# A change to a kernel

A Trainium2 kernel in Tile. Each change is traced through the code before it is run; then its result is given, and at the end why.

## The inputs

From the reference program:

~~~python
D_MODEL = 1024
BATCH = 1
SEQ = 256
DEPTH = 1
CHUNK = 64
SB_BLOCK = 128
SB_HEADS = 8
SB_HEAD_DIM = 64
SB_WIDTH = SB_HEADS * SB_HEAD_DIM
RET_HEADS = 8
RET_QK_DIM = 64
RET_V_DIM = 128
RET_QK_WIDTH = RET_HEADS * RET_QK_DIM
RET_V_WIDTH = RET_HEADS * RET_V_DIM
IN_COLS = 3 * SB_WIDTH + 2 * RET_QK_WIDTH + 2 * RET_V_WIDTH
N_BRANCHES = 2
ROPE_BASE = 10000.0
N_GROUPS = 4
EXPERTS_PER_GROUP = 4
N_EXPERTS = N_GROUPS * EXPERTS_PER_GROUP
TOP_K_IN_GROUP = 2
D_FF_EXPERT = 512
EPS = 1e-6
DEPTH_2 = 2
CTX_LEN = 256
GRID_W = 64
HEAD_DIM = 64
N_MOD = 9
D_FF = 2816
NEG_INF = -1e30
NA_HEADS = 4
NA_WIN_H_MAX = 8
NA_WIN_W = 16
NA_QCB = 16
NA_KCB = 32
NA_WIDTH = NA_HEADS * HEAD_DIM
POOL_WINDOWS = (2, 4, 8, 16)
POOL_GROUPS = 4
POOL_WIDTH = 256
POOL_GC = POOL_WIDTH // POOL_GROUPS
GQA_Q_HEADS = 8
GQA_KV_HEADS = 2
GQA_GROUP = GQA_Q_HEADS // GQA_KV_HEADS
GQA_QB = 128
GQA_Q_WIDTH = GQA_Q_HEADS * HEAD_DIM
GQA_KV_WIDTH = GQA_KV_HEADS * HEAD_DIM
ROPE_THETA = 10000.0
def setup_inputs(seed=0):
    out = dict(first_inputs(seed))
    for name, value in second_inputs(seed + 1).items():
        if name != "x":
            out[name + "_2"] = value
    return out
def setup_inputs(seed=0):
    import zlib
    import numpy as np
    out = dict(_drawn_inputs(seed))
    spreads = {}
    factors = {'b_gate': 4.472,
     'ret_norm_g': 8.0,
     'b_group_router': 8.0,
     'b_expert_router': 4.138,
     'norm_final_g': 2.752,
     'na_rpb_2': 21.489,
     'q_norm_g_2': 8.0,
     'k_norm_g_2': 8.0,
     'norm_ffn_g': 2.675}
    for name, (base, spread) in spreads.items():
        noise = np.random.default_rng([zlib.crc32(name.encode()), seed]).standard_normal(out[name].shape)
        drawn = base * np.exp(spread * noise) if base else spread * noise
        out[name] = __import__('jax').numpy.asarray(drawn.astype(out[name].dtype))
    for name, factor in factors.items():
        out[name] = (out[name] * factor).astype(out[name].dtype)
    return out
~~~

## The kernel

This version passes the check below. Parts that the changes do not touch are left out, as marked.

~~~python
from contextlib import ExitStack
import numpy as np
import concourse.bass as bass
import concourse.tile as tile
from concourse import mybir
F32 = mybir.dt.float32
F32R = mybir.dt.float32r
I32 = mybir.dt.int32
AF = mybir.ActivationFunctionType
ALU = mybir.AluOpType
AX = mybir.AxisListType
PSUM = bass.MemoryType.PSUM
D = 1024
KD = 8
S = 256
T2 = 512
# ... lines 17 to 22 stand in the diff
    "norm_ffn_g", "w_group_router", "b_group_router", "w_expert_router", "b_expert_router",
    "w_exp_gate", "w_exp_up", "w_exp_down", "norm_final_g", "c_2", "ctx_2", "c_ctx_2", "w_ada_2",
    "b_ada_2", "norm_g_2", "ffn1_up_2", "ffn1_down_2", "ffn2_up_2", "ffn2_down_2", "w_in_2",
    "w_out_2", "na_rpb_2", "pool_w_2", "pool_scale_2", "q_norm_g_2", "k_norm_g_2", "final_g_2",
]
def shape_constants():
    f4 = np.float32
# ... lines 30 to 70 left out
        same = (s_ // 64) == (t_ // 64)
# ... lines 72 to 75 left out
    pc = np.zeros((128, 2, 256), f4)
    for j in range(2):
        for m in range(128):
# ... lines 79 to 81 left out
            pc[m, j] = (1.0 / (hi - lo)).astype(f4)
    qc = 63 - p % 64
    kc = np.arange(64)
    c0 = np.clip(qc - 8, 0, 48)
    ok = (kc[None, :] >= c0[:, None]) & (kc[None, :] < c0[:, None] + 16)
# ... lines 87 to 92 left out
    before = (p[:, None] < p[None, :]).astype(f4)
# ... lines 94 to 97 left out
    c["k_pool"] = pc.reshape(128, 512)
# ... lines 99 to 104 left out
    slot = np.tile(np.arange(64, dtype=f4), (128, 1))
# ... lines 106 to 112 left out
def vec_rows(inputs):
    rows = []
    for name, n in VECS:
# ... lines 116 to 118 left out
        rows.append(a.reshape(n, 128))
    return np.ascontiguousarray(np.concatenate(rows, axis=0))
class Stop(Exception):
    pass
def body(tc, I, out, probe=None):
    with ExitStack() as ctx:
        try:
            Builder(tc, I, out, ctx, probe).run()
        except Stop:
            pass
def weave(main, side, n):
    for _ in main:
        for _ in range(n):
            if next(side, None) is None:
                break
    for _ in side:
        pass
def blend(main, side, n):
    due = 0.0
    for _ in main:
        due += n
        while due >= 1.0:
            next(side, None)
            due -= 1.0
    for _ in side:
        pass
class Builder:
    def __init__(self, tc, I, out, ctx, probe):
        self.tc, self.I, self.out, self.ctx, self.probe = tc, I, out, ctx, probe
        self.nc = tc.nc
        self.const = self.pool("const", 1)
        self.raw = self.pool("raw", 3)
# ... lines 151 to 157 stand in the diff
        return self.tc.tile_pool(name=name, bufs=bufs, reuse_waits="tile")
    def mm(self, name="mm"):
        return self.ps.tile([128, 512], F32, tag="mm", name=name, bufs=4)
    def a2(self, name="a2"):
        return self.ps.tile([128, 2, 512], F32, tag="a2", name=name, bufs=2)
    def s512(self, name="sc"):
        return self.scr.tile([128, 512], F32, tag="s", name=name)
    def small(self, shape, name, dt=F32):
        return self.scr.tile(shape, dt, tag="sm_" + name, name=name, bufs=2)
    def dump(self, name, ap):
        if self.probe and name == self.probe[0]:
            self.nc.sync.dma_start(self.probe[1], ap)
            raise Stop
    def rawtile(self):
        p = self.raw
# ... lines 173 to 179 stand in the diff
        v = self.rawtile()[:, :k * cols].rearrange("p (k c) -> p k c", c=cols)
        self.nc.sync.dma_start(v, src)
        return v
    def rows(self, w, r0, k, c0, cols):
        return self.load(w[r0:r0 + 128 * k, c0:c0 + cols].rearrange("(k p) c -> p k c", p=128), k, cols)
    def split_w(self, v):
        k, cols = v.shape[1], v.shape[2]
        r = lambda t: t[:, :k * cols].rearrange("p (k c) -> p k c", c=cols)
        wh = r(self.wsp.tile([128, 1024], F32R, tag="wh", name="wh"))
        wl = r(self.wsp.tile([128, 1024], F32R, tag="wl", name="wl"))
        self.nc.scalar.activation(wh, v, AF.Copy)
        self.nc.vector.tensor_tensor(wl, v, wh.bitcast(F32), ALU.subtract)
        return wh, wl
    def split_a(self, hi, lo, src):
        self.nc.scalar.activation(hi, src, AF.Copy)
        self.nc.vector.tensor_tensor(lo, src, hi.bitcast(F32), ALU.subtract)
    def gemm(self, o, w, act, after=lambda k: None, ks=None):
        wH, wL = w
        n = wH.shape[1]
        mm = self.nc.tensor.matmul
        for k in ks or range(n):
            aH, aL = act(k)
            mm(o, wH[:, k, :], aH, start=(k == 0), stop=False)
            mm(o, wH[:, k, :], aL, start=False, stop=False)
            mm(o, wL[:, k, :], aH, start=False, stop=(k == n - 1))
            after(k)
    def first(self, todo, vs):
        part = lambda v: slice(v * S, (v + 1) * S)
        for w, o in todo:
            self.gemm(o[:, part(vs[0])], w, self.xact(part(vs[0])), lambda k: k % 4 == 3 and self.advance())
        self.settle()
        for v in vs[1:]:
            sl = part(v)
            some = [(w, o[:, sl]) for w, o in todo if sl.stop <= o.shape[-1]]
            for k in range(4):
                for w, o in some:
                    self.gemm(o, w, self.xact(sl), ks=(k,))
            for w, o in some:
                self.gemm(o, w, self.xact(sl), ks=range(4, KD))
    def xact(self, sl):
        return lambda k: (self.xH[:, k, sl], self.xL[:, k, sl])
    def proj(self, w, r0, k, c0, ntile, act, n, cons):
        for c in range(0, ntile, 2):
            v = self.rows(w, r0, k, c0 + c * 128, 256)
            for i in range(2):
                wt = self.split_w(v[:, :, i * 128:(i + 1) * 128])
                p = self.mm("pj")[:, :n]
                self.gemm(p, wt, act)
                cons(c + i, p)
                yield True
# ... lines 230 to 260 left out
    def apply(self, v, rb, A, B, js=range(KD)):
        nc = self.nc
        sl = slice(v * S, (v + 1) * S)
        for j in js:
            t = self.s512("xt")[:, :S]
            nc.vector.scalar_tensor_tensor(t, self.h[:, j, sl], A(j), rb, ALU.mult, ALU.mult)
            hi, lo = self.xH[:, j, sl], self.xL[:, j, sl]
            if B is None:
                self.split_a(hi, lo, t)
# ... lines 270 to 272 left out
    def square(self, v, i, sq):
        nc = self.nc
        t = self.s512("sq")
        hs = self.h[:, 2 * i:2 * i + 2, v * S:(v + 1) * S]
        nc.scalar.activation(t.rearrange("p (j t) -> p j t", j=2), hs, AF.Square)
        if sq and i < 3:
            a = self.s512("sqa")
            nc.gpsimd.tensor_tensor(a, sq.pop(), t, ALU.add)
            t = a
        sq.append(t)
    def normed(self, l, n, v, sq):
        r = self.rstd(sq)
        for _ in range(3):
            yield True
        rb = self.spread(r, "rb")
        yield True
        for i in range(4):
            self.apply(v, rb, lambda j: self.amod[:, l, n, j, v:v + 1],
                       lambda j: self.mods[:, l, 3 * n * 8 + j, v:v + 1], js=(2 * i, 2 * i + 1))
            yield True
    def nps(self, name):
        return self.a2(name)[:, 0, :] if self.norm_a2 else self.mm(name)
    def advance(self, n=1):
        for _ in range(n):
            if next(self.pending, None) is None:
                break
    def settle(self):
        for _ in self.pending:
            pass
    def setup(self):
        nc, I = self.nc, self.I
# ... lines 304 to 307 left out
        self.ident, self.ones, self.tri, self.perm1, self.perm2, self.flip, self.before = (
            sqc[:, i * 128:(i + 1) * 128] for i in range(7))
        self.h = C.tile([128, KD, T2], F32, name="h")
        self.xH = C.tile([128, KD, T2], F32R, name="xH")
        self.xL = C.tile([128, KD, T2], F32R, name="xL")
# ... lines 313 to 315 left out
        for t in range(2):
            for q in range(2):
                nc.scalar.activation(self.s512("xsq"), xs[t][q], AF.Square, accum_out=ss[:, t, q:q + 1])
# ... lines 319 to 323 left out
        self.slot, self.sel, self.unit = k[:, 70:134], k[:, 134:146], k[:, 146:209]
        self.sT = C.tile([128, KD, 64], F32, name="sT")
        nc.vector.memset(self.sT, 0.0)
        self.wr = C.tile([128, KD, 20], F32, name="wr")
# ... lines 328 to 330 left out
        nc.gpsimd.tensor_tensor(self.wr, self.wr, f[:, :, None].to_broadcast([128, KD, 20]), ALU.mult)
        self.br = C.tile([128, 20], F32, name="br")
        for ap, c0, n in ((I["b_group_router"], 0, 4), (I["b_expert_router"], 4, 16)):
            nc.gpsimd.dma_start(self.br[:, c0:c0 + n],
                                bass.AP(tensor=ap.tensor, offset=ap.offset, ap=[[0, 128], [1, n]]))
        self.fin2 = C.tile([128, KD, 2], F32, name="fin2")
# ... lines 337 to 340 left out
        self.amod = C.tile([128, 2, 3, KD, 2], F32, name="amod")
        self.gmod = C.tile([128, 2, 3, KD, 2], F32, name="gmod")
    def first_norm(self, xs, ss):
# ... lines 344 to 348 left out
        dg = self.s512("xdg")
# ... lines 350 to 366 left out
    def token_tiles(self, src):
        xs = [[self.s512("xt") for q in range(2)] for t in range(2)]
# ... lines 369 to 372 left out
    def turn_tokens(self, xs, c0):
        nc = self.nc
        for t in range(2):
            for q in range(2):
# ... lines 377 to 380 left out
                nc.vector.tensor_copy(self.h[:, q * 4:q * 4 + 4, c0 + t * 128:c0 + (t + 1) * 128],
                                      p.rearrange("p (j t) -> p j t", j=4))
    def vector_rows(self):
        nc, I = self.nc, self.I
        rows = self.s512("vrows")[:, :128]
        nc.scalar.dma_start(rows, I["vec_rows"])
        brow = self.s512("brow")[:72, :256].rearrange("p (l c) -> p l c", l=2)
        nc.scalar.dma_start(brow, I["b_ada_2"].rearrange("l (r c) -> r l c", c=128))
        return rows, brow
    def vectors(self, rows, brow):
        nc, I, C = self.nc, self.I, self.const
# ... lines 392 to 397 left out
        nc.tensor.transpose(p[:, :128], rows, self.ident)
# ... lines 399 to 407 left out
    def ada(self, l, n, on_vector):
        V, mm = self.nc.vector, self.nc.tensor.matmul
        ps = self.mm("ada_ps")
# ... lines 411 to 419 left out
        for u in range(6):
# ... lines 421 to 423 left out
            for kh in range(2):
                w = self.rows(self.I["w_ada_2"][l], kh * 512, 4, c * 512, 512)
                for g in range(4):
                    k = kh * 4 + g
                    if on_vector:
# ... lines 429 to 435 left out
                        yield True
# ... lines 437 to 439 left out
                if not on_vector:
                    yield True
            if on_vector:
                late.append((acc, u))
                flush(1)
                yield True
        flush(0)
        yield True
        sb = self.s512("ada_s")
        V.tensor_copy(sb, ps)
        yield True
# ... lines 451 to 460 left out
                self.vec("ng", (l * 3 + n) * 8, 8), ALU.add, ALU.mult)
        V.tensor_scalar(self.gmod[:, l, n], self.mods[:, l, (3 * n + 2) * 8:(3 * n + 3) * 8, :],
                        1.0 if n == 1 else 0.5, None, ALU.mult)
        yield True
    def adas(self, *lns):
        for l, n in lns:
# ... lines 467 to 473 stand in the diff
        full = slice(0, N)
        half = lambda v: slice(v * S, (v + 1) * S)
        with self.sub("hid", 8) as hp, self.sub("rawf", 4) as self.raw_more, \
                self.sub("acc", 2) as self.acc:
# ... lines 478 to 483 stand in the diff
                    vb = self.rows(up, 0, KD, NFF * 128 + c0, 256)
                    todo = []
                    for i in range(2):
                        cs = slice(i * 128, (i + 1) * 128)
                        p = self.a2("pab")
                        todo.append((self.split_w(va[:, :, cs]), p[:, 0, :]))
                        todo.append((self.split_w(vb[:, :, cs]), p[:, 1, :]))
                        if pi == 0 and c == 0 and i == 0 and len(vs) == 2:
                            continue
                        if len(todo) == 4:
                            self.first(todo, vs)
                        else:
                            for w, o in todo:
                                self.gemm(o[:, full], w, self.xact(full))
                        for z in range(0, len(todo), 2):
                            pa, pb = todo[z][1][:, full], todo[z + 1][1][:, full]
                            s = self.s512("fs")[:, full]
# ... lines 501 to 508 stand in the diff
                        for _ in range(pace):
                            next(side, None)
                if pi < len(PARTS) - 1:
                    for dc in range(4):
                        v = self.rows(dn, f0 * 128, nf, dc * 256, 256)
                        for i in range(2):
                            w = self.split_w(v[:, :, i * 128:(i + 1) * 128])
                            p = self.mm("pd")
                            self.gemm(p[:, full], w, lambda f: hid[f])
                            for v2 in range(N // S):
                                self.residual(p[:, half(v2)], 2 * dc + i, l, n, v2)
                        for _ in range(pace // 2):
                            next(side, None)
                else:
                    for _ in side:
                        pass
                    ws = [self.split_w(self.rows(dn, f0 * 128, nf, dc * 256, 256)) for dc in range(4)]
                    for v in sorted(vs):
                        sq = []
                        for d in range(KD):
                            cs = slice(d % 2 * 128, d % 2 * 128 + 128)
                            w = [z[:, :, cs] for z in ws[d // 2]]
                            p = self.mm("pd")[:, :S]
                            self.gemm(p, w, lambda f: (hid[f][0][:, half(v)], hid[f][1][:, half(v)]))
                            self.residual(p, d, l, n, v)
# ... lines 534 to 537 left out
                        if after is not None:
                            self.pending = self.normed(*after, v, sq)
                        else:
                            self.sq = sq
                f0 += nf
            self.raw_more = None
    def residual(self, p, d, l, n, v):
        hs = self.h[:, d, v * S:(v + 1) * S]
        self.nc.vector.scalar_tensor_tensor(hs, p, self.gmod[:, l, n, d, v:v + 1], hs, ALU.mult, ALU.add)
# ... lines 547 to 553 left out
    def block1(self):
        nc, I = self.nc, self.I
        w_in = I["w_in"][0]
        act = self.xact(slice(0, S))
        drain = lambda g: [None for _ in g]
        def chain(*gens):
            for g in gens:
                yield from g
        with self.sub("wsp1", 4) as self.wsp, self.sub("b1", 1) as P:
            dec = P.tile([128, 8, 256], F32, name="dec")
            nc.gpsimd.dma_start(dec, I["k_dec"].rearrange("p (h c) -> p h c", h=8))
            rot = P.tile([128, 512], F32, name="rot1")
            nc.gpsimd.dma_start(rot, I["k_rot"][:, :512])
            cos, sin = rot[:, :256], rot[:, 256:]
            ysH = P.tile([128, 4, S], F32R, name="ysH")
            ysL = P.tile([128, 4, S], F32R, name="ysL")
            rv = P.tile([128, 2, 1024], F32, name="rvt")
            rq = P.tile([128, 4, S], F32, name="rq")
            rk = P.tile([128, 4, S], F32, name="rk")
            rg = self.h[:, :, S:]
            yrH, yrL = self.xH[:, :, S:], self.xL[:, :, S:]
            def vcons(dst):
                def f(t, p):
                    s = self.s512("vs")[:, :S]
# ... lines 578 to 580 left out
            def rcons(dst):
                def f(t, p):
                    s = self.s512("rs")[:, :S]
# ... lines 584 to 586 left out
                    a = self.s512("ra")[:, :S]
# ... lines 588 to 591 left out
            with self.sub("sb", 1) as Q, self.sub("sbw", 2) as W:
                sbc = Q.tile([128, 2, 384], F32, name="sbc")
# ... lines 594 to 596 left out
                q = Q.tile([128, 4, S], F32, name="sbq")
                kt = Q.tile([128, 4, S], F32, name="sbk")
                v = Q.tile([128, 2, 512], F32, name="sbv")
                cp = lambda dst, sc: (lambda t, p: nc.scalar.activation(dst[:, t, :], p, AF.Copy, scale=sc))
                drain(self.proj(w_in, 0, KD, 0, 4, act, S, cp(q, 0.125)))
                self.turn_tokens(self.xs, 0)
                drain(self.proj(w_in, 0, KD, 512, 4, act, S, cp(kt, 1.0)))
                drain(self.proj(w_in, 0, KD, 1024, 4, act, S, vcons(v)))
                hs = [slice(0, 64), slice(64, 128)]
                def sb1(hp):
                    z = self.a2("sbz")
                    for a in range(2):
                        nc.tensor.matmul(z[:, a, :256], kt[hs[a], hp, 0:128], q[hs[a], hp, :],
                                         start=True, stop=True)
                    for a in range(2):
                        nc.tensor.matmul(z[:, a, 256:384], kt[hs[a], hp, 128:256], q[hs[a], hp, 128:256],
                                         start=True, stop=True)
                    zs = W.tile([128, 2, 384], F32, name="zs")
                    nc.vector.tensor_copy(zs, z[:, :, :384])
                    l = W.tile([128, 2, 384], F32, tag="lw", name="lk")
# ... lines 617 to 619 left out
                    sp = W.tile([128, 2, 384], F32, name="sp")
# ... lines 621 to 624 left out
                def sb2(zs, sp):
# ... lines 626 to 630 left out
                    wt = W.tile([128, 2, 384], F32, tag="lw", name="wt")
# ... lines 632 to 634 left out
                def sb3(hp, wt):
                    o = self.mm("sbo")
                    vs = [slice((2 * hp + a) * 64, (2 * hp + a) * 64 + 64) for a in range(2)]
                    for a in range(2):
                        nc.tensor.matmul(o[hs[a], :256], v[:, 0, vs[a]], wt[:, a, :256], start=True, stop=False)
                    for a in range(2):
                        nc.tensor.matmul(o[hs[a], 128:256], v[:, 1, vs[a]], wt[:, a, 256:384],
                                         start=False, stop=True)
                    self.split_a(ysH[:, hp, :], ysL[:, hp, :], o[:, :256])
                def sb():
                    st1, st2 = {}, {}
                    for i in range(6):
                        if i < 4:
                            st1[i] = sb1(i)
                            yield True
                        if 0 <= i - 1 < 4:
                            st2[i - 1] = sb2(*st1.pop(i - 1))
                            yield True
                        if 0 <= i - 2 < 4:
                            sb3(i - 2, st2.pop(i - 2))
                            yield True
                main = chain(self.proj(w_in, 0, KD, 1536, 4, act, S, rcons(rq)),
                             self.proj(w_in, 0, KD, 2048, 4, act, S, rcons(rk)),
                             self.proj(w_in, 0, KD, 2560, 8, act, S, vcons(rv)),
                             self.proj(w_in, 0, KD, 3584, 8, act, S,
                                       lambda t, p: nc.vector.tensor_copy(rg[:, t, :], p)))
                nc.scalar.activation(self.sT[:, :, 30:32],
                                     self.vec("c", 0, 16).rearrange("p (v k) -> p k v", v=2), AF.Silu)
                def both():
                    side = self.ada(0, 0, False)
                    for z in main:
                        next(side, None)
                        yield z
                    for _ in side:
                        yield True
                weave(both(), sb(), 1)
            with self.sub("rt", 1) as G, self.sub("rtw", 2) as W:
                gates = G.tile([128, 16, S], F32, name="gates")
                ys = G.tile([128, 8, S], F32, name="ys")
                hs = [slice(0, 64), slice(64, 128)]
                def ret():
                    ss = self.mm("yss")
                    prev = None
                    for hp in range(5):
                        st = None
                        if hp < 4:
                            sc = self.a2("rsc")
                            for a in range(2):
                                nc.tensor.matmul(sc[:, a, :256], rk[hs[a], hp, 0:128], rq[hs[a], hp, :],
                                                 start=True, stop=True)
                            for a in range(2):
                                nc.tensor.matmul(sc[:, a, 256:384], rk[hs[a], hp, 128:256],
                                                 rq[hs[a], hp, 128:256], start=True, stop=True)
                            st = W.tile([128, 2, 384], F32, name="st")
                            dh = dec[:, 2 * hp:2 * hp + 2, :]
                            nc.vector.tensor_tensor(st[:, :, :256], sc[:, :, :256], dh, ALU.mult)
                            nc.vector.tensor_tensor(st[:, :, 256:], sc[:, :, 256:384], dh[:, :, :128], ALU.mult)
                            yield True
                        if prev is not None:
                            g = hp - 1
                            y = self.mm("ry")
                            for a in range(2):
                                vs = slice((2 * g + a) * 128, (2 * g + a + 1) * 128)
                                o = a * 256
                                nc.tensor.matmul(y[:, o:o + 256], rv[:, 0, vs], prev[:, a, :256],
                                                 start=True, stop=False)
                                nc.tensor.matmul(y[:, o + 128:o + 256], rv[:, 1, vs], prev[:, a, 256:384],
# ... lines 702 to 704 left out
                            sq = self.s512("ysq")
# ... lines 706 to 710 left out
                            yield True
# ... lines 712 to 715 left out
                    for h in range(8):
                        nc.scalar.activation(rg[:, h, :], rg[:, h, :], AF.Silu)
                    yield True
                    for hp in range(4):
                        rbp = self.spread(r[:, 4 * hp:4 * hp + 4], "yrb")
                        yv = ys[:, 2 * hp:2 * hp + 2, :]
                        nc.vector.tensor_tensor(yv, yv, rbp.rearrange("p (a t) -> p a t", a=2), ALU.mult)
                        for a in range(2):
                            h = 2 * hp + a
                            nc.vector.scalar_tensor_tensor(ys[:, h, :], ys[:, h, :], self.vec("ret", h),
                                                           rg[:, h, :], ALU.mult, ALU.mult)
                            self.split_a(yrH[:, h, :], yrL[:, h, :], ys[:, h, :])
                        yield True
                main = chain(
                    self.proj(I["w_gate"][0], 0, KD, 0, 16, act, S,
# ... lines 731 to 735 left out
                def mcons(t, p):
                    s = self.s512("ms")[:, :S]
                    nc.vector.tensor_tensor(s, p, gates[:, 8 + t, :], ALU.mult)
                    nc.vector.tensor_tensor(s, gates[:, t, :], s, ALU.add)
                    self.split_a(mH[:, t, :], mL[:, t, :], s)
                sq = []
                xs = self.token_tiles(I["ctx_2"])
                for t, _ in enumerate(self.proj(I["w_ret_out"][0], 0, KD, 0, 8,
# ... lines 744 to 748 left out
                self.pending = self.normed(0, 0, 1, sq)
                hsq = []
                lg = self.lg = self.a2("lg")[:, 0, :]
                def logits(k):
                    for t in range(2):
                        nc.tensor.matmul(lg[:, t * 20:t * 20 + 20], self.h[:, k, t * 128:(t + 1) * 128],
                                         self.wr[:, k, :], start=(k + t == 0), stop=(k + t == KD))
# ... lines 756 to 762 left out
                for _ in self.proj(I["w_out"][0], 0, KD, 0, 8, lambda k: (mH[:, k, :], mL[:, k, :]), S, hcons):
                    self.advance()
                self.settle()
                for k in range(KD - 2, KD):
# ... lines 767 to 769 left out
    def sbout(self, gates, act):
        nc = self.nc
        gv = gates.rearrange("p t s -> p (t s)")
        for i in range(4):
            nc.scalar.activation(gv[:, i * 1024:(i + 1) * 1024], gv[:, i * 1024:(i + 1) * 1024], AF.Sigmoid)
        yield from self.proj(self.I["w_sb_out"][0], 0, 4, 0, 8, act, S,
                             lambda t, p: nc.vector.tensor_tensor(gates[:, t, :], p, gates[:, t, :], ALU.mult))
# ... lines 777 to 787 stand in the diff
            nc.tensor.matmul(pp[:, 16:32], self.ones, sel[:, 0, :], start=False, stop=True)
            for t in range(2):
                nc.tensor.matmul(pp[:, 32:48], self.ones, sel[:, t, :], start=(t == 0), stop=(t == 1))
            mc = P.tile([128, 1], F32, name="mc")
            V.tensor_reduce(mc, pp[:, 32:48], AX.X, ALU.max)
            mi = P.tile([128, 1], I32, name="mi")
            V.tensor_scalar(mi, mc, -1.0, None, ALU.add)
            V.tensor_scalar(mi, mi, 6, None, ALU.logical_shift_right)
            pos = P.tile([128, 2, 16], F32, name="pos")
# ... lines 797 to 799 left out
            for t in range(2):
                for q in range(2):
                    p = self.a2("hnt")[:, 0, :] if q else self.mm("hnt")
                    for j in range(4):
                        nc.tensor.transpose(p[:, j * 128:(j + 1) * 128],
                                            self.h[:, q * 4 + j, t * 128:(t + 1) * 128], self.ident)
# ... lines 806 to 815 stand in the diff
                V.tensor_scalar(pos2, pos2, -64.0, None, ALU.add)
                for _ in self.experts(pos2, comb, hH, hL, P, W, {}):
                    pass
# ... lines 819 to 826 stand in the diff
        if c < 8:
            return self.rows(I[("w_exp_gate", "w_exp_up")[c // 4]][0, e], c // 2 % 2 * 512, 4, 0, 512)
        return self.rows(I["w_exp_down"][0, e], (c - 8) // 2 * 256, 2, 0, 1024)
    def experts(self, pos, comb, hH, hL, P, W, ready):
        nc, I = self.nc, self.I
        V = nc.vector
        mm = nc.tensor.matmul
# ... lines 834 to 836 left out
        def chunk(p, c):
            w = ready.pop((p, c), None)
            return w if w is not None else self.expert_chunk(p, c)
        def gather(n):
# ... lines 841 to 845 left out
            xg[n] = P.tile([128, KD, 256], F32, tag="xg", name="xg", bufs=2)
            for k2 in range(KD // 2):
                p = self.mm("xgp")
                for i in range(2):
                    cs = slice((2 * k2 + i) * 128, (2 * k2 + i + 1) * 128)
                    o = p[:, i * 256:(i + 1) * 256]
                    mm(o, hH[0][:, cs], gs[0], start=True, stop=False)
                    mm(o, hL[0][:, cs], gs[0], start=False, stop=False)
                    mm(o, hH[1][:, cs], gs[1], start=False, stop=False)
                    mm(o, hL[1][:, cs], gs[1], start=False, stop=True)
# ... lines 856 to 864 left out
        gs = P.tile([128, 8], F32, name="gs")
# ... lines 866 to 879 left out
        both = ((0,), (1,)) if self.raw_loop is not None else ((0, 1),)
        gather(0)
        for p in range(8):
            es = (2 * p, 2 * p + 1)
            pr = self.a2("egu")
            for m in range(2):
                for kh in range(2):
                    for aa in both:
                        w = {a: chunk(p, m * 4 + kh * 2 + a) for a in aa}
                        for kk in range(4):
                            for a in aa:
# ... lines 891 to 896 stand in the diff
                    gather(p // 2 + 1)
            s = self.s512("es")
            nc.scalar.activation(s, pr[:, 0, :], AF.Silu)
            V.scalar_tensor_tensor(s, s, gs[:, p:p + 1], pr[:, 1, :], ALU.mult, ALU.mult)
            pt = self.mm("ept")
            for f in range(4):
                nc.tensor.transpose(pt[:, f * 128:(f + 1) * 128], s[:, f * 128:(f + 1) * 128], self.ident)
            hT = W.tile([128, 4, 128], F32, name="hT", bufs=2)
            V.tensor_copy(hT, pt.rearrange("p (f s) -> p f s", f=4))
            y = self.a2("ey")
            for fh in range(2):
                for aa in both:
                    w = {a: chunk(p, 8 + fh * 2 + a) for a in aa}
                    for ff in range(2):
                        f = fh * 2 + ff
                        for n in range(2):
# ... lines 913 to 918 stand in the diff
                self.split_a(yH[:, n * 512:(n + 1) * 512], yL[:, n * 512:(n + 1) * 512], y[:, n, :])
            sqs = []
            for i in range(4):
                o = self.mm("eo")
                for dd in range(2):
                    cs = slice((2 * i + dd) * 128, (2 * i + dd + 1) * 128)
# ... lines 925 to 929 left out
                if p == 7 and self.raw_loop is None:
                    sq = self.s512("sq").rearrange("p (j t) -> p j t", j=2)
                    nc.scalar.activation(sq, hs, AF.Square)
                    sqs.append(sq)
            if sqs:
                self.sums = self.a2("sums")[:, 0, :]
                for j in range(KD):
# ... lines 937 to 939 left out
            yield p
    def two_norms(self, ss):
# ... lines 942 to 954 left out
        am = self.small([128, KD], "am")
        V.tensor_tensor(am, self.amod[:, 0, 0, :, 0], self.vec("fin1", 0, 8), ALU.mult)
        for _ in range(3):
            yield True
        rb = self.spread(r, "rb")
        yield True
        for i in range(4):
            self.apply(0, rb[:, :S], lambda j: am[:, j:j + 1], lambda j: self.mods[:, 0, j, 0:1],
                       js=(2 * i, 2 * i + 1))
            yield True
        for j in range(KD):
            hs = self.h[:, j, :S]
            V.scalar_tensor_tensor(hs, hs, self.vec("fin1", j), rb[:, S:], ALU.mult, ALU.mult)
    def route(self, lg, rs, P):
        nc = self.nc
        V = nc.vector
        A = lambda shape, name: P.tile(shape, F32, name="rt_" + name)
# ... lines 972 to 1010 left out
    def gates_of_route(self):
# ... lines 1012 to 1024 left out
        dn = A([128, 2, 1], "dn")
        V.tensor_scalar(dn, e2, 1.0, None, ALU.add)
        g1 = A([128, 2, 1], "g1")
        V.reciprocal(g1, dn)
# ... lines 1029 to 1036 left out
    def mix(self, l):
        nc, I = self.nc, self.I
        full = l == 0
        w_in = I["w_in_2"][l]
        NX = 512 if full else 256
        with self.sub("mx", 1) as P, self.sub("mxw", 2) as W:
            def width(ct):
                return 512 if (full or ct in (2, 3, 4, 5, 12, 13)) else 256
            def weights(c):
                v = self.rows(w_in, 0, KD, c * 256, 256)
                return [self.split_w(v[:, :, i * 128:(i + 1) * 128]) for i in range(2)]
            first = []
            for c in (6, 4):
                for i, w in enumerate(weights(c)):
                    first.append((2 * c + i, w, self.mm("pj")))
            rot = P.tile([128, 512], F32, name="rot2")
            nc.gpsimd.dma_start(rot, I["k_rot"][:, 512:])
            cos, sin = rot[:, :256], rot[:, 256:]
            pcn = P.tile([128, 2, 256], F32, name="pcn")
            nc.gpsimd.dma_start(pcn, I["k_pool"].rearrange("p (j t) -> p j t", j=2))
            bias = P.tile([128, 2, 4, 256], F32, name="bias")
# ... lines 1058 to 1068 left out
            pw = P.tile([128, 2, 128], F32, name="pw")
# ... lines 1070 to 1073 left out
            qa = P.tile([128, 2, 512], F32, name="qa")
            ka = P.tile([128, 2, 512], F32, name="ka")
            va = P.tile([128, 4, 256], F32, name="va")
            ub = P.tile([128, 2, 2, 272], F32, name="ub")
            nc.gpsimd.memset(ub, 0.0)
            qc = P.tile([128, 5, 512], F32, name="qc")
            k2 = P.tile([128, 2, 512], F32, name="k2")
            vc = P.tile([128, 4, 128], F32, name="vc")
            oF = P.tile([128, 4, 512], F32, name="oF")
            ss = self.a2("qss").rearrange("p a b -> p (a b)")
            g8 = P.tile([128, 1], F32, name="g8")
            nc.vector.tensor_scalar(g8, self.vec("qn", l), 0.125, None, ALU.mult)
            def cons(ct, p):
# ... lines 1087 to 1091 left out
                elif ct < 6 or ct == 13:
                    s = self.s512("vs")
# ... lines 1094 to 1099 left out
                else:
                    t = ct - 8
                    nc.vector.tensor_copy(qc[:, t, :n], p)
                    sq = self.s512("qsq")[:, :n]
# ... lines 1104 to 1108 left out
            self.norm_a2 = True
            self.first([(w, p[:, :width(ct)]) for ct, w, p in first], range(2))
            self.norm_a2 = False
            for ct, w, p in first:
                cons(ct, p[:, :width(ct)])
            def rest():
                for c in (5, 3, 0, 1, 2):
                    for i, w in enumerate(weights(c)):
# ... lines 1117 to 1119 left out
                        self.gemm(p, w, self.xact(slice(0, n)), ks=range(4))
                        yield True
                        self.gemm(p, w, self.xact(slice(0, n)), ks=range(4, KD))
                        cons(ct, p)
                        yield True
                    if c == 3:
                        pooled.extend(self.pool_sums(ub, pcn, NX))
            def side():
                yield from self.qk_norm(l, ss, qc, k2, g8, cos, sin, full, P)
                yield from self.attend(1, qc, k2, vc, None, oF, full, W)
            def w_out(k0, n, c0, cols):
                return self.split_w(self.rows(I["w_out_2"][l], k0 * 128, n, c0, cols))
            def most():
                for c in range(4):
                    v = self.rows(I["w_out_2"][l], 256, 6, c * 256, 256)
                    for i in range(2):
                        w = self.split_w(v[:, :, i * 128:(i + 1) * 128])
                        p = self.mm("po")[:, :NX]
                        act = lambda k: (self.xH[:, k + 2, :NX], self.xL[:, k + 2, :NX])
                        self.gemm(p, w, act, ks=range(3))
                        yield True
                        self.gemm(p, w, act, ks=range(3, 6))
                        for v2 in range(NX // S):
                            self.residual(p[:, v2 * S:(v2 + 1) * S], 2 * c + i, l, 1, v2)
                        yield True
            pooled = []
            main = rest()
            for _ in range(4):
                next(main)
            blend(main, side(), 2.25 if full else 1.75)
            self.pool_mix(l, pooled, pw, NX)
            for t in range(4):
                self.split_a(self.xH[:, 4 + t, :NX], self.xL[:, 4 + t, :NX], oF[:, t, :NX])
            blend(most(), self.attend(0, qa, ka, va, bias, oF, full, W), 0.75 if full else 0.5)
            ws = [w_out(0, 2, c * 512, 512) for c in range(2)]
            for v in range(NX // S):
                sl = slice(v * S, (v + 1) * S)
                sq = []
                for d in range(KD):
                    cs = slice(d % 4 * 128, d % 4 * 128 + 128)
                    p = self.mm("po")[:, :S]
                    self.gemm(p, [z[:, :, cs] for z in ws[d // 4]], self.xact(sl))
                    self.residual(p, d, l, 1, v)
# ... lines 1163 to 1166 left out
                self.pending = self.normed(l, 2, v, sq)
        self.dump(f"m_{l}", self.h)
    def qk_norm(self, l, ss, qc, k2, g8, cos, sin, full, P):
        nc = self.nc
        NX = 512 if full else 256
        sv = ss[:, :40].rearrange("p (t c a) -> p t c a", t=5, a=2)
        v = P.tile([128, 5, 4, 2], F32, name="qv")
        if not full:
# ... lines 1175 to 1180 left out
        for _ in range(3):
            yield True
# ... lines 1183 to 1193 left out
        def turn(t):
            pp = self.mm("qpp")[:, :256]
            nc.tensor.matmul(pp, self.perm2, qc[:, t, :256], start=True, stop=True)
            a_ = self.s512("qra")[:, :256]
# ... lines 1198 to 1217 left out
    def attend(self, kind, q, k, v, bias, oF, full, W):
        nc = self.nc
        mm = nc.tensor.matmul
# ... lines 1221 to 1225 left out
        def scores(hp, qt):
# ... lines 1227 to 1252 left out
            for i in range(n):
                a, j = divmod(i, m)
                sl = slice(j * nk, (j + 1) * nk)
# ... lines 1256 to 1295 left out
        for hp in range(nh // 2):
# ... lines 1297 to 1337 left out
            nc.vector.tensor_scalar(z, p, self.vec("ps", l * 2 + j), None, ALU.mult)
# ... lines 1339 to 1354 left out
    def run(self):
        I = self.I
# ... lines 1357 to 1359 left out
        self.wsp = self.pool("wsp", 4, reuse_waits="tile")
# ... lines 1361 to 1385 left out
    I = {}
    for name, a in arrays.items():
        I[name] = nc.dram_tensor(name, a.shape, mybir.dt.from_np(a.dtype), kind="ExternalInput").ap()
# ... lines 1389 to 1393 left out
~~~

## The check

Each version is built for the chip and then run in the instruction-level simulator with its race detector on. The run must end, and the outputs must be finite and agree with the reference within bounds. A version can fail by a data race, a semaphore race, a deadlock, NaN or inf, wrong values, a read of memory that it has not written, or a refusal by the build. The simulator fills memory that was never written with NaN and refuses most reads of bytes that still belong to an earlier tile. Tile gives a tile its slot at its first write; tiles of one tag take their slots in the order in which the code first writes them, while other ready work may be reordered; a deadlock over slots is found when the kernel is built.

## Change 1, to the kernel above

~~~diff
--- before.py
+++ after.py
@@ -17,6 +17,7 @@
 EPS = 1e-6
 NFF = 22
 PARTS = (6, 6, 6, 4)
+EARLY = 1
 NEG = -1e30
 _INS = [
     "x", "norm_mix_g", "w_in", "w_gate", "b_gate", "w_sb_out", "w_ret_out", "ret_norm_g", "w_out",
@@ -151,7 +152,7 @@
         self.scr = self.pool("scr", 7)
         self.ps = self.pool("ps", 1, space=PSUM)
         self.raw_more, self.raw_loop, self.raw_n = None, None, 0
-        self.pending, self.norm_a2 = iter(()), False
+        self.pending, self.early, self.norm_a2 = iter(()), iter(()), False
     def pool(self, name, bufs, **k):
         return self.ctx.enter_context(self.tc.tile_pool(name=name, bufs=bufs, **k))
     def sub(self, name, bufs):
@@ -173,7 +174,7 @@
         if self.raw_loop is not None:
             p = self.raw_loop
         elif self.raw_more is not None:
-            p = self.raw if self.raw_n % 7 < 3 else self.raw_more
+            p = self.raw if self.raw_n % self.raws < 3 else self.raw_more
             self.raw_n += 1
         return p.tile([128, 2048], F32, tag="raw", name="raw")
     def load(self, src, k, cols):
@@ -467,7 +468,7 @@
             yield from self.ada(l, n, True)
     def ffn(self, l, n, up, dn, vs, side, pace, after):
         nc = self.nc
-        self.raw_n = 0
+        self.raw_n, self.raws = 0, 7
         if len(vs) == 1:
             self.settle()
         N = 256 * len(vs)
@@ -478,6 +479,8 @@
             f0 = 0
             for pi, nf in enumerate(PARTS):
                 hid = []
+                N = 256 if l + n == 0 and pi == EARLY else 256 * len(vs)
+                full = slice(0, N)
                 for c in range(nf // 2):
                     c0 = (f0 + 2 * c) * 128
                     va = self.rows(up, 0, KD, c0, 256)
@@ -501,8 +504,8 @@
                             nc.scalar.activation(s, pa, AF.Silu)
                             t = self.s512("ft")[:, full]
                             nc.vector.tensor_tensor(t, s, pb, ALU.mult)
-                            hH = hp.tile([128, N], F32R, tag="hH", name="hH")
-                            hL = hp.tile([128, N], F32R, tag="hL", name="hL")
+                            hH, hL = (hp.tile([128, 256 * len(vs)], F32R, tag=x, name=x)[:, full]
+                                      for x in ("hH", "hL"))
                             self.split_a(hH, hL, t)
                             hid.append((hH, hL))
                         todo = []
@@ -777,11 +780,16 @@
     def moe(self):
         nc, I = self.nc, self.I
         V = nc.vector
-        with self.sub("moe", 1) as P, self.sub("moew", 1) as W, self.sub("rawm", 4) as self.raw_more:
-            hH = [P.tile([128, 1024], F32R, name=f"hnH{t}") for t in range(2)]
-            hL = [P.tile([128, 1024], F32R, name=f"hnL{t}") for t in range(2)]
+        self.raw_n, self.raws = 0, 6
+        with self.sub("wspe", 2) as self.wsp, self.sub("hide", PARTS[EARLY]) as E, self.sub("hn", 1) as Q, \
+                self.sub("moe", 1) as P, self.sub("moew", 1) as W, self.sub("rawm", 3) as self.raw_more:
+            hH = [Q.tile([128, 1024], F32R, name=f"hnH{t}") for t in range(2)]
+            hL = [Q.tile([128, 1024], F32R, name=f"hnL{t}") for t in range(2)]
             rs = self.rs
+            self.early = self.early_ffn(E)
+            self.fill(3)
             comb, sel = self.route(self.lg, rs, P)
+            self.fill(3)
             pp = self.mm("pos")
             nc.tensor.matmul(pp[:, 0:16], self.before, sel[:, 0, :], start=True, stop=True)
             nc.tensor.matmul(pp[:, 16:32], self.before, sel[:, 1, :], start=True, stop=False)
@@ -806,10 +814,11 @@
                     hi, lo = hH[t][:, q * 512:(q + 1) * 512], hL[t][:, q * 512:(q + 1) * 512]
                     nc.scalar.activation(hi, p, AF.Copy, scale=rs[:, t:t + 1])
                     V.scalar_tensor_tensor(lo, p, rs[:, t:t + 1], hi.bitcast(F32), ALU.mult, ALU.subtract)
+            self.fill(1)
             self.gates_of_route()
             more = nc.values_load(mi[0:1, 0:1], min_val=0, max_val=3)
             order = [(p, c) for p in range(8) for c in range(12)]
-            ready = {pc: self.expert_chunk(*pc) for pc in order[:7]}
+            ready = {pc: self.expert_chunk(*pc) for pc in order[:4]}
             pos2 = P.tile([128, 2, 16], F32, name="pos2")
             V.tensor_copy(pos2, pos)
             with self.sub("rawo", 1) as self.raw_loop, self.tc.For_i(0, more, 1):
@@ -819,8 +828,45 @@
             self.raw_loop = None
             for _ in self.experts(pos, comb, hH, hL, P, W, ready):
                 pass
+            for _ in self.early:
+                pass
             self.raw_more = None
         self.pending = self.two_norms(self.sums)
+    def fill(self, n):
+        for _ in range(n):
+            next(self.early, None)
+    def early_ffn(self, E):
+        nc, I = self.nc, self.I
+        up, dn = I["ffn1_up_2"][0], I["ffn1_down_2"][0]
+        f0, nf = sum(PARTS[:EARLY]), PARTS[EARLY]
+        sl = slice(S, 2 * S)
+        hid = []
+        def fetch(c):
+            c0 = (f0 + 2 * c) * 128
+            return [self.rows(up, 0, KD, m + c0, 256) for m in (0, NFF * 128)]
+        nxt = fetch(0)
+        for c in range(nf // 2):
+            cur, nxt = nxt, fetch(c + 1) if 2 * c + 2 < nf else None
+            for i in range(2):
+                p = self.mm("pab")
+                for m in range(2):
+                    w = self.split_w(cur[m][:, :, i * 128:(i + 1) * 128])
+                    for ks in (range(4), range(4, KD)):
+                        self.gemm(p[:, m * S:(m + 1) * S], w, self.xact(sl), ks=ks)
+                        yield True
+                s, t = self.s512("fs")[:, :S], self.s512("ft")[:, :S]
+                nc.scalar.activation(s, p[:, :S], AF.Silu)
+                nc.vector.tensor_tensor(t, s, p[:, S:], ALU.mult)
+                hid.append([E.tile([128, S], F32R, tag=x, name=x) for x in ("eH", "eL")])
+                self.split_a(*hid[-1], t)
+        for dc in range(4):
+            v = self.rows(dn, f0 * 128, nf, dc * 256, 256)
+            for i in range(2):
+                w = self.split_w(v[:, :, i * 128:(i + 1) * 128])
+                p = self.mm("pd")[:, :S]
+                self.gemm(p, w, lambda f: hid[f])
+                self.residual(p, 2 * dc + i, 0, 0, 1)
+                yield True
     def expert_chunk(self, p, c):
         I = self.I
         e = 2 * p + c % 2
@@ -891,6 +937,8 @@
                                 mm(pr[a * 64:a * 64 + 64, m, :],
                                    xg[p // 2][:, kh * 4 + kk, es[a] % 4 * 64:es[a] % 4 * 64 + 64], w[a][:, kk, :],
                                    start=(kh == 0 and kk == 0), stop=(kh == 1 and kk == 3))
+                    if self.raw_loop is None:
+                        self.fill(1)
             if p % 2 == 0:
                 slot_gates(p // 2)
                 if p < 6:
@@ -913,6 +961,8 @@
                             for a in aa:
                                 mm(y[a * 64:a * 64 + 64, n, :], hT[:, f, a * 64:a * 64 + 64],
                                    w[a][:, ff, n * 512:(n + 1) * 512], start=(f == 0), stop=(f == 3))
+                if self.raw_loop is None:
+                    self.fill(1)
             yH = W.tile([128, 1024], F32R, name="yH")
             yL = W.tile([128, 1024], F32R, name="yL")
             for n in range(2):
~~~

### Trace

1. The hunks, in order.
- `EARLY = 1` selects part 1 of `PARTS`: `f0 = 6`, `nf = 6`.
- `__init__` gains `self.early`.
- `rawtile` takes its modulus from `self.raws`; `ffn` sets 7.
- `ffn` uses `N = 256` in part 1 of layer 0, `n` 0; `hH`, `hL` stay full width, sliced.
- `moe` opens `wspe` (2), `hide` (6), `hn` (1), shrinks `rawm` to 3, sets `raws = 6`, calls `fill(3)`, `fill(3)`, `fill(1)`, and prefetches 4 chunks.
- `early_ffn` and `fill` are new: tags `raw`, `mm`, `s`, `wh`, `wl`, `eH`, `eL`; reads `xH`, `xL`; updates `h[:, d, 256:512]`.
- `experts` calls `fill(1)` outside the loop.

2. Is `self.raws` set before it is read? It is read only under `elif self.raw_more is not None`. The printed setters of `raw_more` to a pool are `moe` and `ffn`, and each sets `raws` first.

3. Is the arithmetic covered once? `N = 256` makes the narrowed part do columns 0:256, with `range(N // S)` giving `v2 = 0`. `early_ffn` does `sl = slice(256, 512)` for tiles 6..11: `c0 = 768, 1024, 1280`, up halves at `m = 0` and 2816, `dn` rows from 768, `residual(p, 2 * dc + i, 0, 0, 1)`. Parts 2 and 3 reset `N` to 512. `first` needs `pi == 0`, so part 1 takes the plain branch.

4. Are the operands written? `xH[:, k, 256:]` comes from `self.pending = self.normed(0, 0, 1, sq)`, drained by `self.settle()` in `block1`. `gmod[:, 0, 0]` comes from `self.ada(0, 0, False)`, drained in `both()`. `two_norms` applies only `v = 0`, so the normed context is not recomputed from the updated `h`. The experts' own update of `h` is in lines left out.

5. PSUM group in `p = self.mm("pab")`. Group `m = 0` starts at `k == 0` and stops at `k == 7` in columns 0:256; group `m = 1` then starts in 256:512 of the same bank. The Trainium skill, PSUM — Partial Sum Buffer, states that a starting matmul clears the written bits of the bank and leaves the data, and matmuls run in program order. Group 0 is finished by then, so `p[:, :S]` keeps its sum. Other matmuls between yields go to other tiles.

6. Raw slots by hand. `raw_n % 6 < 3` gives: n0-2 `raw`, n3-5 `rawm`, n6-8 `raw`, n9-11 `rawm`. Tile n reuses the slot of tile n-6. First `next`: `fetch(0)` is n0, n1; `fetch(1)` is n2, n3. Yields per `c`: 2 × 2 × 2 = 8. Fills before the loop: 7. Yields 1-4 are `c=0, i=0`; 5-6 are `i=1, m=0`; yield 7 follows the split of `cur[1]` for `i=1`. So all reads of n0 and n1 are issued before the loop. `order[:4]` takes n4, n5, n6, n7; n6 and n7 reuse n0 and n1, whose readers are done. All six slots are live across the loop, and the loop draws from `rawo`. No slot is short here.

7. After the loop, `p = 0`. Fills fall after each `kh` (four) and each `fh` (two).
- Chunks 0, 1 (n4, n5) are consumed. Fill gives yield 8.
- Chunks 2, 3 (n6, n7) are consumed. Fill finishes `c=0`, runs `fetch(2)` = n8, n9, splits n2 for `i=0`, yield 9.
- n8 needs the slot of n2. n2 is last read at `c=1, i=1, m=0`, before yield 13. n9 needs n3, last read before yield 15.
- Chunks 4, 5 are n10, n11, loaded by `nc.sync.dma_start` after n8 and n9. Their matmuls are issued before yields 10 and 11.

8. Do these waits close a cycle? In `raw`, n6 and n7 are free once chunks 2, 3 are consumed, so a free-pool allocator gives n8 a slot at once; step 6's fixed n-6 rule is too strict, since the slots of a tag are drawn from whichever is released. Recount by pool. `raw`: n2 held, n8 takes one (held until `c=2`), one slot floats. `rawm`: n3 held, n4 and n5 released, n9 takes one, one floats. Chunks 4, 5 are n10 and n11, both in `rawm`, with one floating slot. Outside the loop `both = ((0, 1),)`, so `w = {a: chunk(...)}` holds both, and the matmuls alternate `a` inside `kk` into `pr`.

9. Can n11 get a slot? n10 frees after its `kk = 3` matmul; n11 otherwise waits for n3. The `a = 0` matmuls write `pr[0:64, m, :]`, the `a = 1` ones `pr[64:128, m, :]`: disjoint partitions of one bank on one engine. If Tile reorders, all four n10 matmuls run and n11 takes that slot. If the writes are chained in code order, n11 needs n3 released: its splits at `i=0` and `i=1`, `m=1`, through `wh`/`wl` with 2 slots, written in code order. Those need the gemms of yields 9-12 to finish, which depend only on `xH`, `xL`, `mm` slots and splits, not on `pr`.

10. The `mm` tag, 4 slots, first written in code order. Before the loop `pab` for `c=0, i=1` stays open across `For_i`; the loop body has three other slots, and `xgp`, `ept`, `eo` are each evacuated singly. The split of n3 for `i=0` (yield 11) needs only the split order. The split for `i=1, m=1` (yield 15) is preceded by splits at yields 9, 11, 13; with 2 slots it needs the gemm of yield 11-12 done, which writes the `pab` opened at yield 9, before chunk 4's matmuls. So n3 can be released without `pr`, `ept` or `eo`. With reordering of ready work the cycle does not close: n11 gets n3's slot. The same pattern recurs for n12, n13 in `raw` with n2 and n8 held; n2's last split (yield 13) is likewise independent of the experts.

11. The end. Yields total 24 + 8 = 32; 7 before the loop, 25 after at 6 per `p`, finished in `p = 4`. The `dn` tile is 6 × 256 = 1536 ≤ 2048, each split 768 ≤ 1024. `hide` holds six `eH` and six `eL`, matching six appends. `s` and `t` are written and consumed within one fill.

12. State across the loop. `wh`/`wl` of yield 7 and the half-summed `pab` outlive `For_i`; they belong to pools opened outside it, and the loop's matmuls use other banks, so the bits of that bank stand.

13. Space. New per partition: `wspe` 16 KiB, `hide` 12 KiB, less 8 KiB from `rawm`: growth 20 KiB. `ffn` is unchanged. The total in `moe` cannot be formed, as lines are left out. `self.wsp` is restored after `moe` at line 1360, which opens a pool.

14. Weighing. No wrong index, unwritten read or PSUM fault shows in the printed lines. The riskiest new access is the load of chunks (0,4), (0,5) into `rawm` while n3 and n9 are held; it is closed by the split `self.split_w(cur[m][...])` of n3 not depending on any expert tile. A slot deadlock remains the next risk, then space. The forecast is a pass.

Verdict before the run: it passes the check (chance of passing: 62 in 100).

### Result

The version deadlocked.

~~~text
DeadlockException: Deadlock detected!
Tile raw_4709 (needed by I-4710, InstDMACopy from kernel.py::182) is waiting for a slot of tag 'raw' (without tag= or offset=, a tile's tag is its name) of pool 'rawm' (bufs=3); all of that tag's slots are held by raw_3197, raw_3430, raw_3432.
Tile raw_4707 (needed by I-4708, InstDMACopy from kernel.py::182) is waiting for a slot of tag 'raw' (without tag= or offset=, a tile's tag is its name) of pool 'raw' (bufs=3); all of that tag's slots are held by raw_3195, raw_3434, raw_3436.
Tile wh_4899 (needed by I-4901, InstActivation from kernel.py::191) is waiting for a slot of tag 'wh' (without tag= or offset=, a tile's tag is its name) of pool 'wspe' (bufs=2); all of that tag's slots are held by wh_4712, wh_4764.
Tile xgp_3460 (needed by I-3443, BassTileLoopBlock from kernel.py::824) is waiting for a slot of tag 'mm' of pool 'ps' (bufs=4); only 1 of that tag's slots is held (by pab_3306), but this control-flow block can't start until as many are free as its body uses.
If the tiles on a line above must be live at the same time, raise bufs= for their tag or give some of them another tag.
  line 1440, in kernel: with tile.TileContext(nc) as tc:
~~~

## Trying a fix

The last message line is the root: the loop block of `xgp_3460` waits for tag `mm`, whose only held slot is `pab_3306`, so its body wants all 4. That `pab` is the one of `c=0, i=1`: opened at the fifth `next`, and left open by seven fills. Its readers, `Silu` into `fs` and the product, stand behind yield 8, after the loop; `fs` shares tag `s` with the body's tiles and so likely cannot be written first. `raw_3430` to `raw_3436` are the prefetched chunks, consumed only after the loop, so the `raw` lines follow from it. The fault is the yield before the evacuation, together with `fill(1)`. A repair must close `pab` before the loop. An eighth fill alone stops before `Silu`, a ninth opens another `pab`; so the yield has to move.

~~~diff
--- before.py
+++ after.py
@@ -815,5 +815,5 @@
                     nc.scalar.activation(hi, p, AF.Copy, scale=rs[:, t:t + 1])
                     V.scalar_tensor_tensor(lo, p, rs[:, t:t + 1], hi.bitcast(F32), ALU.mult, ALU.subtract)
-            self.fill(1)
+            self.fill(2)
             self.gates_of_route()
             more = nc.values_load(mi[0:1, 0:1], min_val=0, max_val=3)
@@ -854,5 +854,6 @@
                     for ks in (range(4), range(4, KD)):
                         self.gemm(p[:, m * S:(m + 1) * S], w, self.xact(sl), ks=ks)
-                        yield True
+                        if m == 0 or ks.start == 0:
+                            yield True
                 s, t = self.s512("fs")[:, :S], self.s512("ft")[:, :S]
                 nc.scalar.activation(s, p[:, :S], AF.Silu)
@@ -860,4 +861,5 @@
                 hid.append([E.tile([128, S], F32R, tag=x, name=x) for x in ("eH", "eL")])
                 self.split_a(*hid[-1], t)
+                yield True
         for dc in range(4):
             v = self.rows(dn, f0 * 128, nf, dc * 256, 256)
~~~

Eight fills now end with both `pab` tiles of `c=0` evacuated, so all four `mm` slots can be free for the loop. The count stays 32 yields. `fetch(2)` moves to the first fill after it; chunk 5 then needs n3's slot, and n3's last split needs only the gemms of yields 9 to 12. Those precede `ept` in `mm` order. A remaining risk is a slot cycle that the first one hid. Chance of passing: 77 in 100.

The patched version passed the check.

The run confirms that with the moved `yield True` and `fill(2)` together the build finds an order and the check passes; neither hunk was run alone, and the patched version was not run on a chip. The patch cures the fault. It gives up one point where expert work could come between a `pab`'s last gemm and its evacuation. With the yield moved, four fills would also leave no `pab` open, but n0 and n1 would then still await their last splits, so fewer chunks could be prefetched; this was not run. The try's "must" and "has to move" are too strict: with no fill before the loop no `pab` would be open there either, at the price of the early work. The tie to tag `s` stays an inference.

## Why change 1 failed

The deciding rule comes from the message: a control-flow block cannot start until as many slots of a tag are free as the tiles first written in its body use. Three free slots of `mm` are not enough for a body that draws `xgp`, `ept` and `eo`. The loop waits for `pab`, and the release of `pab` lies behind the loop. In the kernel before the change no printed `mm` tile stayed live across `For_i`.

On a chip. The build stops while the instructions are being ordered, so no program exists and nothing reaches a chip.

The trace in hindsight. Step 10 reached the place and closed it wrongly: "the loop body has three other slots, and `xgp`, `ept`, `eo` are each evacuated singly." It assumed that a loop block takes slots one at a time, as straight-line code does. The body's use of `mm` was never counted: `gather` opens four `xgp` tiles (`range(KD // 2)`) and each `p` opens four `eo` tiles, against `bufs=4` with one held.

Step 10's later claim, "n3 can be released without `pr`, `ept` or `eo`", leaves out the loop. The last split of n3 waits for gemms into a `pab` of `c=1`, and that tile is first written after the loop body's tiles of tag `mm`. So the claim can help only once the loop is able to start, and the step's "the cycle does not close" is false.

Step 12 tested only pool lifetime and the bank's written bits. Step 14 ranked the `rawm` loads as the riskiest access. The patched version still holds a prefetched `up` tile (n3) in `rawm` across the loop and builds, so that was not the cause.

To carry over. When a generator is advanced partway before a `For_i`, count the yields to see which tiles it leaves live at loop entry. The same holds for any tile that stays live across a control-flow block. For each tag that the body also draws from, check that `bufs` less the held tiles covers the slots the body uses.
